# Order of the GpSimd work at the start of each attention phase and at the hand-over from sample attention to the output projection

A Trainium2 kernel in raw Bass, reviewed for correctness before it was run.

## The reference

~~~python
import math
import jax, jax.numpy as jnp
from jax import lax
import numpy as np
D_MODEL = 1024
BATCH = 1
SEQ = 1024
DEPTH = 1
DEC_BATCH = 1
DEC_SEQ = 512
PAST_LEN = 128
HEAD_DIM = 64
NA_HEADS = 8
WG_HEADS = 8
WG_KV_HEADS = 2
WG_GROUP = WG_HEADS // WG_KV_HEADS
NA_WIDTH = NA_HEADS * HEAD_DIM
WG_WIDTH = WG_HEADS * HEAD_DIM
WG_KV_WIDTH = WG_KV_HEADS * HEAD_DIM
MIX_WIDTH = NA_WIDTH + WG_WIDTH
IN_WIDTH = 3 * NA_WIDTH + WG_WIDTH + 2 * WG_KV_WIDTH
D_FF = -(-8 * D_MODEL // (3 * 256)) * 256
GRID_W = 64
NA_WIN_ROWS = 8
NA_WIN_COLS = 16
N_META = 16
WINDOW = 128
BLOCK = 128
T5_BUCKETS = 32
T5_MAX_DIST = 128
EPS = 1e-6
NEG_INF = -1e30
SPLITS = (NA_WIDTH, 2 * NA_WIDTH, 3 * NA_WIDTH, 3 * NA_WIDTH + WG_WIDTH,
          3 * NA_WIDTH + WG_WIDTH + WG_KV_WIDTH)
kernel_name = "hybrid_na_swa_encoder"
def _rmsnorm(x, g):
    xf = x.astype(jnp.float32)
    y = xf * lax.rsqrt(jnp.mean(xf * xf, axis=-1, keepdims=True) + EPS)
    return (y * g.astype(jnp.float32)).astype(x.dtype)
def _t5_bucket(rel):
    half = T5_BUCKETS // 2
    max_exact = half // 2
    ret = jnp.where(rel > 0, half, 0)
    n = jnp.abs(rel)
    nf = jnp.maximum(n, 1).astype(jnp.float32)
    large = max_exact + (jnp.log(nf / max_exact) / math.log(T5_MAX_DIST / max_exact)
                         * (half - max_exact)).astype(jnp.int32)
    large = jnp.minimum(large, half - 1)
    return ret + jnp.where(n < max_exact, n, large)
def _softmax_with_sink(logits, sink):
    s = jnp.broadcast_to(sink, logits.shape[:-1] + (1,))
    p = jax.nn.softmax(jnp.concatenate([logits, s], axis=-1), axis=-1)
    return p[..., :-1]
def _neighbourhood_attn(q, k, v, rpb):
    B, L = q.shape[0], q.shape[1]
    N = L - N_META
    rows = N // GRID_W
    wr = min(NA_WIN_ROWS, rows)
    wc = NA_WIN_COLS
    scale = HEAD_DIM ** -0.5
    qm, km, vm = q[:, :N_META], k[:, :N_META], v[:, :N_META]
    qg = q[:, N_META:].reshape(B, rows, GRID_W, NA_HEADS, HEAD_DIM)
    kg = k[:, N_META:].reshape(B, rows, GRID_W, NA_HEADS, HEAD_DIM)
    vg = v[:, N_META:].reshape(B, rows, GRID_W, NA_HEADS, HEAD_DIM)
    row_start = jnp.clip(jnp.arange(rows) - wr // 2, 0, rows - wr)
    cols = jnp.arange(GRID_W)
    col_start = jnp.clip(cols - wc // 2, 0, GRID_W - wc)
    col_idx = col_start[:, None] + jnp.arange(wc)[None, :]
    dcol = col_idx - cols[:, None]
    rpb32 = rpb.astype(jnp.float32)
    def row_fn(r):
        rs = row_start[r]
        q_r = lax.dynamic_index_in_dim(qg, r, axis=1, keepdims=False)
        k_rows = lax.dynamic_slice_in_dim(kg, rs, wr, axis=1)
        v_rows = lax.dynamic_slice_in_dim(vg, rs, wr, axis=1)
        k_win = k_rows[:, :, col_idx]
        v_win = v_rows[:, :, col_idx]
        drow = rs + jnp.arange(wr) - r
        bias = rpb32[:, drow[None, :, None] + NA_WIN_ROWS - 1,
                     dcol[:, None, :] + NA_WIN_COLS - 1]
        s_win = jnp.einsum('bqhd,bwqchd->bhqwc', q_r, k_win).astype(jnp.float32) * scale + bias[None]
        s_meta = jnp.einsum('bqhd,bmhd->bhqm', q_r, km).astype(jnp.float32) * scale
        logits = jnp.concatenate([s_meta, s_win.reshape(B, NA_HEADS, GRID_W, wr * wc)], axis=-1)
        p = jax.nn.softmax(logits, axis=-1).astype(v.dtype)
        p_meta = p[..., :N_META]
        p_win = p[..., N_META:].reshape(B, NA_HEADS, GRID_W, wr, wc)
        return (jnp.einsum('bhqm,bmhd->bqhd', p_meta, vm)
                + jnp.einsum('bhqwc,bwqchd->bqhd', p_win, v_win))
    out = lax.map(row_fn, jnp.arange(rows))
    out = out.transpose(1, 0, 2, 3, 4).reshape(B, N, NA_WIDTH)
    s_m = jnp.einsum('bmhd,bnhd->bhmn', qm, km).astype(jnp.float32) * scale
    p_m = jax.nn.softmax(s_m, axis=-1).astype(v.dtype)
    out_m = jnp.einsum('bhmn,bnhd->bmhd', p_m, vm).reshape(B, N_META, NA_WIDTH)
    return jnp.concatenate([out_m, out], axis=1)
def _windowed_gqa(q, k, v, t5_table, sink):
    B, L = q.shape[0], q.shape[1]
    N = L - N_META
    nblk = N // BLOCK
    scale = HEAD_DIM ** -0.5
    t5 = t5_table.astype(jnp.float32)
    sink_b = sink.astype(jnp.float32).reshape(WG_KV_HEADS, WG_GROUP, 1, 1)
    qm, km, vm = q[:, :N_META], k[:, :N_META], v[:, :N_META]
    qr, kr, vr = q[:, N_META:], k[:, N_META:], v[:, N_META:]
    qb = qr.reshape(B, nblk, BLOCK, WG_KV_HEADS, WG_GROUP, HEAD_DIM)
    pad = ((0, 0), (BLOCK, BLOCK), (0, 0), (0, 0))
    kp = jnp.pad(kr, pad)
    vp = jnp.pad(vr, pad)
    band_idx = jnp.arange(nblk)[:, None] * BLOCK + jnp.arange(3 * BLOCK)[None, :]
    kb = kp[:, band_idx]
    vb = vp[:, band_idx]
    i = jnp.arange(BLOCK)
    j = jnp.arange(3 * BLOCK)
    rel_band = (j[None, :] - BLOCK) - i[:, None]
    s_idx = jnp.arange(nblk)[:, None, None] * BLOCK - BLOCK + j[None, None, :]
    mask = (s_idx >= 0) & (s_idx < N) & (jnp.abs(rel_band)[None] <= WINDOW)
    bias_band = t5[_t5_bucket(rel_band)].transpose(2, 0, 1).reshape(
        WG_KV_HEADS, WG_GROUP, BLOCK, 3 * BLOCK)
    s_band = jnp.einsum('bnihgd,bnjhd->bnhgij', qb, kb).astype(jnp.float32) * scale + bias_band
    s_band = jnp.where(mask[None, :, None, None], s_band, NEG_INF)
    t_pos = jnp.arange(nblk)[:, None] * BLOCK + i[None, :]
    rel_meta = jnp.arange(N_META)[None, None, :] - (N_META + t_pos[:, :, None])
    bias_meta = t5[_t5_bucket(rel_meta)].transpose(0, 3, 1, 2).reshape(
        nblk, WG_KV_HEADS, WG_GROUP, BLOCK, N_META)
    s_meta = jnp.einsum('bnihgd,bmhd->bnhgim', qb, km).astype(jnp.float32) * scale + bias_meta[None]
    p = _softmax_with_sink(jnp.concatenate([s_meta, s_band], axis=-1), sink_b).astype(v.dtype)
    out = (jnp.einsum('bnhgim,bmhd->bnihgd', p[..., :N_META], vm)
           + jnp.einsum('bnhgij,bnjhd->bnihgd', p[..., N_META:], vb))
    out = out.reshape(B, N, WG_WIDTH)
    qmg = qm.reshape(B, N_META, WG_KV_HEADS, WG_GROUP, HEAD_DIM)
    k_mq = jnp.concatenate([km, kr[:, :BLOCK]], axis=1)
    v_mq = jnp.concatenate([vm, vr[:, :BLOCK]], axis=1)
    qpos = jnp.arange(N_META)
    kpos = jnp.arange(N_META + BLOCK)
    rel_m = kpos[None, :] - qpos[:, None]
    mask_m = (kpos[None, :] < N_META) | (jnp.abs(rel_m) <= WINDOW)
    bias_m = t5[_t5_bucket(rel_m)].transpose(2, 0, 1).reshape(
        WG_KV_HEADS, WG_GROUP, N_META, N_META + BLOCK)
    s_m = jnp.einsum('bmhgd,bjhd->bhgmj', qmg, k_mq).astype(jnp.float32) * scale + bias_m
    s_m = jnp.where(mask_m, s_m, NEG_INF)
    p_m = _softmax_with_sink(s_m, sink_b).astype(v.dtype)
    out_m = jnp.einsum('bhgmj,bjhd->bmhgd', p_m, v_mq).reshape(B, N_META, WG_WIDTH)
    return jnp.concatenate([out_m, out], axis=1)
def _layer(x, t5_table, norm1_g, w_in, qn_a_g, kn_a_g, rpb_a, qn_b_g, kn_b_g, sink_b,
           outn_a_g, outn_b_g, w_out, norm2_g, w_gate, w_up, w_down):
    B, L = x.shape[0], x.shape[1]
    h = _rmsnorm(x, norm1_g)
    proj = h @ w_in
    qa, ka, va, qb, kb, vb = jnp.split(proj, SPLITS, axis=-1)
    qa = _rmsnorm(qa.reshape(B, L, NA_HEADS, HEAD_DIM), qn_a_g)
    ka = _rmsnorm(ka.reshape(B, L, NA_HEADS, HEAD_DIM), kn_a_g)
    va = va.reshape(B, L, NA_HEADS, HEAD_DIM)
    qb = _rmsnorm(qb.reshape(B, L, WG_HEADS, HEAD_DIM), qn_b_g)
    kb = _rmsnorm(kb.reshape(B, L, WG_KV_HEADS, HEAD_DIM), kn_b_g)
    vb = vb.reshape(B, L, WG_KV_HEADS, HEAD_DIM)
    oa = _neighbourhood_attn(qa, ka, va, rpb_a)
    ob = _windowed_gqa(qb, kb, vb, t5_table, sink_b)
    mix = jnp.concatenate([_rmsnorm(oa, outn_a_g), _rmsnorm(ob, outn_b_g)], axis=-1)
    x = x + mix @ w_out
    h = _rmsnorm(x, norm2_g)
    x = x + (jax.nn.silu(h @ w_gate) * (h @ w_up)) @ w_down
    return x
def _encode(x, meta_tokens, t5_table, norm1_g, w_in, qn_a_g, kn_a_g, rpb_a, qn_b_g, kn_b_g,
            sink_b, outn_a_g, outn_b_g, w_out, norm2_g, w_gate, w_up, w_down):
    B = x.shape[0]
    meta = jnp.broadcast_to(meta_tokens[None].astype(x.dtype), (B, N_META, x.shape[-1]))
    h = jnp.concatenate([meta, x], axis=1)
    for l in range(DEPTH):
        h = _layer(h, t5_table, norm1_g[l], w_in[l], qn_a_g[l], kn_a_g[l], rpb_a[l],
                   qn_b_g[l], kn_b_g[l], sink_b[l], outn_a_g[l], outn_b_g[l], w_out[l],
                   norm2_g[l], w_gate[l], w_up[l], w_down[l])
    return h[:, N_META:]
def setup_inputs(seed: int = 0) -> dict:
    key = jax.random.key(seed)
    ks = jax.random.split(key, 20)
    f32 = jnp.float32
    def nrm(k, shape, scale):
        return jax.random.normal(k, shape, f32) * scale
    def gain(k, shape):
        return 1.0 + 0.02 * jax.random.normal(k, shape, f32)
    return {
        "x_prompt": nrm(ks[0], (BATCH, SEQ, D_MODEL), 1.0),
        "x_sample": nrm(ks[1], (DEC_BATCH, DEC_SEQ, D_MODEL), 1.0),
        "meta_tokens": nrm(ks[2], (N_META, D_MODEL), 1.0),
        "t5_table": nrm(ks[3], (T5_BUCKETS, WG_HEADS), 0.1),
        "norm1_g": gain(ks[4], (DEPTH, D_MODEL)),
        "w_in": nrm(ks[5], (DEPTH, D_MODEL, IN_WIDTH), D_MODEL ** -0.5),
        "qn_a_g": gain(ks[6], (DEPTH, HEAD_DIM)),
        "kn_a_g": gain(ks[7], (DEPTH, HEAD_DIM)),
        "rpb_a": nrm(ks[8], (DEPTH, NA_HEADS, 2 * NA_WIN_ROWS - 1, 2 * NA_WIN_COLS - 1), 0.1),
        "qn_b_g": gain(ks[9], (DEPTH, HEAD_DIM)),
        "kn_b_g": gain(ks[10], (DEPTH, HEAD_DIM)),
        "sink_b": nrm(ks[11], (DEPTH, WG_HEADS), 0.5),
        "outn_a_g": gain(ks[12], (DEPTH, NA_WIDTH)),
        "outn_b_g": gain(ks[13], (DEPTH, WG_WIDTH)),
        "w_out": nrm(ks[14], (DEPTH, MIX_WIDTH, D_MODEL), MIX_WIDTH ** -0.5),
        "norm2_g": gain(ks[15], (DEPTH, D_MODEL)),
        "w_gate": nrm(ks[16], (DEPTH, D_MODEL, D_FF), D_MODEL ** -0.5),
        "w_up": nrm(ks[17], (DEPTH, D_MODEL, D_FF), D_MODEL ** -0.5),
        "w_down": nrm(ks[18], (DEPTH, D_FF, D_MODEL), D_FF ** -0.5),
    }
def reference(x_prompt, x_sample, meta_tokens, t5_table, norm1_g, w_in, qn_a_g, kn_a_g, rpb_a,
              qn_b_g, kn_b_g, sink_b, outn_a_g, outn_b_g, w_out, norm2_g, w_gate, w_up, w_down):
    y_prompt = _encode(x_prompt, meta_tokens, t5_table, norm1_g, w_in, qn_a_g, kn_a_g, rpb_a,
                       qn_b_g, kn_b_g, sink_b, outn_a_g, outn_b_g, w_out, norm2_g,
                       w_gate, w_up, w_down)
    y_sample = _encode(x_sample, meta_tokens, t5_table, norm1_g, w_in, qn_a_g, kn_a_g, rpb_a,
                       qn_b_g, kn_b_g, sink_b, outn_a_g, outn_b_g, w_out, norm2_g,
                       w_gate, w_up, w_down)
    return (y_prompt, y_sample)
_drawn_inputs = setup_inputs
def setup_inputs(seed=0):
    import zlib
    import numpy as np
    out = dict(_drawn_inputs(seed))
    spreads = {}
    factors = {'qn_a_g': 4.822,
     'kn_a_g': 5.285,
     'qn_b_g': 4.968,
     'kn_b_g': 4.933,
     'sink_b': 8.0,
     'outn_a_g': 15.765,
     'outn_b_g': 15.586,
     'norm2_g': 5.117,
     't5_table': 3.443,
     'rpb_a': 3.094}
    for name, (base, spread) in spreads.items():
        noise = np.random.default_rng([zlib.crc32(name.encode()), seed]).standard_normal(out[name].shape)
        drawn = base * np.exp(spread * noise) if base else spread * noise
        out[name] = __import__('jax').numpy.asarray(drawn.astype(out[name].dtype))
    for name, factor in factors.items():
        out[name] = (out[name] * factor).astype(out[name].dtype)
    return out
~~~

## The kernel before

This version passed the check below.

Parts that the change does not touch are left out, as marked.

~~~python
from contextlib import ExitStack
import numpy as np
import concourse.bass as bass
from concourse import mybir
F32 = mybir.dt.float32
F32R = mybir.dt.float32r
ALU = mybir.AluOpType
ACT = mybir.ActivationFunctionType
P = 128
D = 1024
KT = D // P
SEG = 512
NSEG = 3
NA = 8
HD = 64
META = 16
FF = 2816
NF = FF // P
GRID = 64
SCALE = HD ** -0.5
EPS = 1e-6
WIN = 384
MK = META + 2
KEYS = MK + WIN
SLOTS = NA + 4
SEG_TILES = SEG // P
GEO = {"prompt": (16, 8), "sample": (8, 16)}
NT = {"prompt": 8, "sample": 4}
SEGS = {"prompt": (0, 1), "sample": (2,)}
PAD_A = 32
LEN_A = 800
LEN_BM = 144
LEN_B = 656
REL_M = 271
REL_B = 767
LEN_T5 = REL_M + REL_B
MASKED = -1e30
PHASES = [("prompt", "A"), ("prompt", "B"), ("sample", "A"), ("sample", "B")]
GROUP = 4
RING = 3
# ... lines 41 to 46 left out
def hybrid_encoder_layer(nc, x_prompt, x_sample, meta_tokens, t5_table, norm1_g, w_in, qn_a_g, kn_a_g,
# ... lines 48 to 52 left out
    BASE, END = 16512, 229344
# ... lines 54 to 186 left out
    line_a_dram = nc.dram_tensor("line_a_dram", [6, NA, LEN_A], F32, kind="Internal").ap()
    line_b_dram = nc.dram_tensor("line_b_dram", [3, NA, LEN_B], F32, kind="Internal").ap()
    table_a = nc.dram_tensor("table_a", [2, 3, NA, P, WIN], F32, kind="Internal").ap()
    table_b = nc.dram_tensor("table_b", [3, NA, P, KEYS], F32, kind="Internal").ap()
    y_dram = nc.dram_tensor("y_dram", [8, P, D], F32, kind="Internal").ap()
    rt_dram = nc.dram_tensor("rt_dram", [16, 16, P], F32, kind="Internal").ap()
    ht_dram = nc.dram_tensor("ht_dram", [P, KT, SEG], F32, kind="Internal").ap()
    with ExitStack() as ctx:
        bank = [ctx.enter_context(nc.psum_tensor(f"bank{i}", [P, 512], F32)) for i in range(8)]
        def sem(name):
            return ctx.enter_context(nc.semaphore(name))
# ... lines 198 to 230 left out
        w_hi = sem("w_hi")
        w_lo = sem("w_lo")
        mm_done = sem("mm_done")
        squared = sem("squared")
# ... lines 235 to 248 left out
        bias_in = [sem(f"bias_in{i}") for i in range(3)]
        bias_ready = sem("bias_ready")
        q_hi = sem("q_hi")
        q_hi_pool = sem("q_hi_pool")
# ... lines 253 to 338 left out
        END_OF = {}
# ... lines 340 to 429 left out
        HEADS = [(a, p, hh) for a in range(4) for p in range(4) for hh in range(2)]
        TILES = {"prompt": (0, 128), "sample": (128, 192)}
        SEQ_OF = {1: "prompt", 2: "sample"}
        HEADS_OF = {"prompt": (0, 16), "sample": (16, 32)}
# ... lines 434 to 438 left out
        class Head:
            def __init__(self, h):
# ... lines 441 to 444 left out
                self.rows, self.cols = GEO[self.seq]
                self.first, self.end = first_tile(h), first_tile(h + 1)
                deep = self.seq == "sample"
                self.ahead = 2 if deep else 1
                self.qs = qs[self.seq][h % (4 if deep else 2)]
                self.q_free = first_tile(max(h - (3 if deep else 1), 16 if deep else 0))
# ... lines 451 to 547 left out
        PASS = NF // 2
        LAST = NSEG * PASS
# ... lines 550 to 556 left out
        X, Y, Z, W = (bank[i][:, 0:2 * P] for i in (0, 1, 2, 3))
        SLOT_BANK = (X, Y, Z, X, W, Z, W)
        SLOT_FRESH = (0, 1, 2, 4, 5)
        A21_OR_S2, S1 = (bank[i][:, :].rearrange("p (k c) -> p k c", c=P) for i in (7, 6))
        S_NEEDED = {1: 4, 2: 3, 4: 2, 5: 4}
        ST_POOL = (0, 3, 4, 5, 6)
        T_NEEDED = {1: 4, 2: 4, 4: 6, 6: 8}
# ... lines 564 to 575 left out
        ORDER = ((1, 1), (0, 1), (1, 0))
        DOWN_BANK = (bank[4], bank[5])
# ... lines 578 to 583 left out
        def _(sp):
# ... lines 585 to 613 left out
            def lay_out_a0(c):
                R, W = GEO["prompt"]
# ... lines 616 to 625 left out
            def weight_loads(g):
                for it in range(1, 9):
# ... lines 628 to 631 left out
                    for slot in range(2):
                        if g or it > 1:
                            sp.wait_ge(w_lo, 18 * g + it * 2 + slot - 1)
                            weight_load(kind, slot, i)
                        if g == 0 and slot == 1 and it > 1:
# ... lines 637 to 645 left out
            with nc.allow_non_contiguous_dma("bias rows of 31 and per-head gains"):
# ... lines 647 to 663 left out
                for slot in range(2):
                    sp.wait_ge(w_lo, slot + 1)
                    weight_load("q", slot, 1)
                later_x(0)
# ... lines 668 to 672 left out
                for q, seq in enumerate(("prompt", "sample")):
                    R, W = GEO[seq]
# ... lines 675 to 699 left out
            def bias_load(h):
                H = Head(h)
                head = H.p * 2 + H.hh
                if H.group == "A":
                    if h % 16 == 0:
                        sp.wait_ge(table_a_out[h // 16], 16 * H.cols)
                    else:
                        wait(sp, bias_ready, max(H.rows_free, h // 16 * 16))
                    for k in range(3):
                        sp.dma_start(H.bias_rows(k), table_a[h // 16][k, head]).then_inc(bias_in[h % 3], 16)
# ... lines 710 to 716 left out
            def double_q(h):
                H = Head(h)
                sp.wait_ge(*q_raised(h))
                sp.dma_start(f32(H.qs[0][H.other, :]), f32(H.qs[0][H.own, :])).then_inc(q_dup[H.hh], 16)
            def store_sums(pair):
                nt = Head(2 * pair).nt
                sp.wait_ge(rt_out, pair + 1)
                sp.dma_start(rt_dram[pair, 0:2 * nt, :], rt_sb[0:2 * nt, :]).then_inc(rt_stored, 16)
            def spread_sums(pair):
                H = Head(2 * pair)
                if pair in (0, 8):
                    sp.wait_ge(k_lo, 10 if pair == 0 else 15)
                sp.wait_ge(o_scaled, H.rinv_free)
                sp.wait_ge(rt_stored, 16 * (pair + 1))
                for hh in range(2):
                    row = rt_dram[pair, hh * H.nt:hh * H.nt + H.nt, :].rearrange("(o t) q -> o (t q)", o=1)
                    sp.dma_start(H.rinv_q()[64 * hh:64 * hh + 64, :], row.broadcast_to((64, H.nt * P))
                                 ).then_inc(rt_spread[pair % 2], 16)
            def lay_out_a1(c):
                R, W = GEO["sample"]
                src = line_a_dram[3, 0:1, PAD_A + (R - 1) * 3 * W - c:][0]
                src = bass.AP(src.tensor, src.offset, [[LEN_A, 3 * NA], [-3 * W, R], [1, WIN]])
                dst = table_a[1].rearrange("k h (r c) j -> (k h) r c j", c=W)[:, :, c, :]
                sp.dma_start(dst, src).then_inc(table_a_out[1], 16)
            def attention_first(seq):
                first = HEADS_OF[seq][0]
                sp.wait_ge(w_lo, 36 if seq == "prompt" else 54)
                sp.dma_start(mask_a[:, :, :], c_mask_a[first // 16]).then_inc(att_const, 16)
                bias_load(first)
            def attention_loads(seq):
                first, end = HEADS_OF[seq]
                ahead = Head(first).ahead
                if ahead == 2:
                    bias_load(first + 1)
                    double_q(first + 2)
                for h in range(first, end):
                    if h + ahead < end:
                        bias_load(h + ahead)
                    if first < h < end - ahead:
                        double_q(h + ahead)
                    if h < 16:
                        lay_out_a1(h)
                    if h % 2 == 0 and h > first:
                        store_sums(h // 2 - 1)
                    if h % 2 == 1 and h > first + 1:
                        spread_sums(h // 2 - 1)
                    if h == 10:
                        sp.wait_ge(bias_ready, 8)
                        first_weights(2)
                    if h in (18, 20):
                        wo_load(2 if h == 18 else 3)
                    if h in (25, 27):
                        sp.wait_ge(bias_ready, 24)
                        wo_load(0 if h == 25 else 1)
                if seq == "prompt":
                    sp.wait_ge(scored, first_tile(end - 1))
                    fetch_turned(0)
                    sp.wait_ge(scored, first_tile(end))
                    fetch_turned(1)
                store_sums(end // 2 - 1)
                spread_sums(end // 2 - 1)
            for slot in range(2):
                sp.wait_ge(w_lo, 17 + slot)
                weight_load("q", slot, 0)
            weight_loads(1)
            attention_first("prompt")
            attention_loads("prompt")
            weight_loads(2)
            attention_first("sample")
            attention_loads("sample")
            gate_cols = w_gate[0].rearrange("(k p) c -> p k c", p=P)
            up_cols = w_up[0].rearrange("(k p) c -> p k c", p=P)
            def ffn_load(raw, cols, s_in, c):
                sp.dma_start(raw[:, :, :], cols[:, :, bass.ds(c * 2 * P, 2 * P)]).then_inc(s_in, 16)
            def ffn_down(pair):
                for j in range(2):
                    sp.dma_start(draw[j][:, :], w_down[0, bass.ds((pair * 2 + j) * P, P), :]).then_inc(down_in, 16)
            def out_tile(t):
                return y_of["prompt"][t * P:(t + 1) * P, :] if t < 8 else y_of["sample"][(t - 8) * P:(t - 7) * P, :]
            def store_y(g):
                for t in range(4):
                    sp.wait_ge(y_add, 8 * (PASS * (g + 1) - 1) + 2 * t + 2)
                    sp.dma_start(out_tile(4 * g + t), y[:, t, :]).then_inc(stored[t], 16)
            def load_y(g):
                for t in range(4):
                    sp.wait_ge(stored[t], 16 * g)
                    sp.dma_start(y[:, t, :], y_dram[4 * g + t - 4]).then_inc(y_again[t], 16)
            def ffn_cycle(c, g, q):
                last = q == PASS - 1 and g == NSEG - 1
                column = 0 if q == PASS - 1 else c - PASS * g + 1
                if not last:
                    sp.wait_ge(st_lo_pool, c * 10 + 5)
                    ffn_load(graw, gate_cols, gate_in, column)
                if q == 1 and g:
                    store_y(g - 1)
                    load_y(g)
                if q != 0 or g:
                    sp.wait_ge(down_lo, c * 2)
                    ffn_down(c - PASS * g)
                if not last:
                    sp.wait_ge(st_lo_pool, c * 10 + 10)
                    ffn_load(uraw, up_cols, up_in, column)
                if q == 0 and g == 0:
                    sp.wait_ge(turned2, 24)
                    for i in (2, 3):
                        sp.wait_ge(y_spilled[i], 32)
                    ffn_down(0)
            sp.wait_ge(o_done, TILES["sample"][1] // GROUP)
            for k in range(4, KT):
                if k == 6:
                    sp.wait_ge(o_scaled, 16)
                wo_load(k)
            sp.dma_start(g2[:, :], norm2_g.broadcast_to((P, D))).then_inc(g2_in, 16)
            x_tiles = [x_of[q].rearrange("(t p) d -> p t d", p=P) for q in ("prompt", "sample")]
            sp.wait_ge(wo_lo, 2)
            sp.dma_start(y[:, 0:4, :], x_tiles[0][:, 0:4, :]).then_inc(y_in[0], 16)
            sp.wait_ge(wo_lo, KT)
            sp.dma_start(y[:, 4:8, :], x_tiles[0][:, 4:8, :]).then_inc(y_in[1], 16)
            sp.dma_start(y[:, 8:12, :], x_tiles[1]).then_inc(y_in[2], 16)
            ffn_load(graw, gate_cols, gate_in, 0)
            for t in range(4, 12):
                sp.wait_ge(mix_add, 2 * t + 2)
                sp.dma_start(y_dram[t - 4], y[:, t, :]).then_inc(y_spilled[(t - 4) // 2], 16)
                if t == 7:
                    sp.wait_ge(y_spilled[0], 32)
                    sp.wait_ge(xn2_done, 6)
                    ffn_load(uraw, up_cols, up_in, 0)
            cycles(sp, ffn_cycle)
            store_y(NSEG - 1)
            for t in range(4):
                sp.wait_ge(stored[t], 16 * NSEG)
        @blk.gpsimd
        def _(pool):
            pool.memset(line_a[:, :], 0.0).then_inc(line_zero, 1)
            def weight_lo(G):
                pool.wait_ge(w_hi, G + 1)
                pool.tensor_tensor(wl[G % 2][:, :, :], wraw[G % 2][:, :, :], f32(wh[G % 2][:, :, :]),
                                   ALU.subtract).then_inc(w_lo, 1)
            def project(g):
                for H in range(18):
                    if H < 16 or g == 0:
                        weight_lo(18 * g + H + 2)
            def raise_q(h):
                H = Head(h)
                pool.wait_ge(scored, H.q_free)
                for src, hi, _ in H.q_parts():
                    op = pool.tensor_copy(hi, src)
                op.then_inc(q_hi_pool, 1)
            def lower_q(h):
                H = Head(h)
                pool.wait_ge(*q_raised(h))
                for src, hi, lo in H.q_parts():
                    op = pool.tensor_tensor(lo, src, f32(hi), ALU.subtract)
                op.then_inc(q_lo, 1)
                pool.wait_ge(q_lo, h + 1)
            def masks(h):
                H = Head(h)
                pool.wait_ge(bias_in[h % 3], bias_count(h))
                if H.bias_free > TILES[H.seq][0]:
                    pool.wait_ge(maxed, H.bias_free)
                if H.group == "B":
                    sinks = sink[:, H.p * 2 + H.hh:H.p * 2 + H.hh + 1]
                    for k in range(3):
                        b_ = H.bias_kind(k, MK)
                        pool.tensor_copy(b_[:, META:META + 1], sinks)
                        op = pool.memset(b_[:, META + 1:MK], MASKED)
                    op.then_inc(bias_ready, 1)
                    return
                for t in (0, 1, H.nt - 1):
                    k, n = kind_of_tile(t, H.nt), len(blocks_of_tile(t, H.nt))
                    b_ = H.bias_of(t)[:, MK:].rearrange("p (k r c) -> p k r c", k=n, c=H.cols)
                    r_ = H.bias_rows(k).rearrange("p (r k c) -> p k r c", k=3, c=H.cols)[:, 0:n]
                    m_ = mask_a[:, k, :].rearrange("p (k r c) -> p k r c", k=3, c=H.cols)[:, 0:n]
                    op = pool.tensor_tensor(b_, r_, m_, ALU.add)
                op.then_inc(bias_ready, 1)
            def meta_values(h):
                H = Head(h)
                wait(pool, o_done, H.bd_free // GROUP)
                for j, src in enumerate((vmh, vml)):
                    v = f32(src[:, H.v_col:H.v_col + HD]).rearrange("p (o d) -> p o d", o=1)
                    own = block[:, GROUP * j:GROUP * j + GROUP].rearrange("p (t o) -> p t o", o=1)
                    op = pool.tensor_tensor(H.bd[:, j], v.broadcast_to((P, GROUP, HD)),
                                            own.broadcast_to((P, GROUP, HD)), ALU.mult)
                op.then_inc(vm_ready, 1)
            def scale_pair(pair):
                pool.wait_ge(rt_spread[pair % 2], 32 * (pair // 2 + 1))
                pool.wait_ge(o_out, first_tile(2 * pair + 2) // GROUP)
                for o, r_ in Head(2 * pair).scale_parts():
                    op = pool.tensor_tensor(o, o, r_, ALU.mult)
                op.then_inc(o_scaled, 1)
            def mix_lo(i, slot):
                waits_apart(pool, (ms_hi, i * 2 + slot + 1))
                pool.tensor_tensor(msl[slot][:, :, :], mix_tile(i, slot), f32(msh[slot][:, :, :]),
                                   ALU.subtract).then_inc(ms_lo, 1)
            def keep_meta(g):
                pool.wait_ge(expd, GROUP * g + GROUP)
                wait(pool, m_turned, g - 1)
                first = GROUP * (g % 2)
                pool.tensor_copy(pmeta[:, g % 2, :].rearrange("p (t m) -> p t m", m=META),
                                 logit[:, first:first + GROUP, 0:META]).then_inc(meta_kept, 1)
            def attention(seq):
                first, end = HEADS_OF[seq]
                ahead = Head(first).ahead
                for h in range(first, first + ahead + 1):
                    pool.wait_ge(w_lo, 36 if seq == "prompt" else 54)
                    lower_q(h)
                pool.wait_ge(att_const, 16 * (first // 16 + 1))
                pool.wait_ge(mm_done, 36 if seq == "prompt" else 54)
                for h in range(first, first + ahead):
                    masks(h)
                meta_values(first)
                for h in range(first, end):
                    H = Head(h)
                    if h > first and seq == "prompt":
                        keep_meta(H.first // GROUP - 1)
                    raised = first < h < end - ahead and q_raised(h + ahead)[0] is q_hi_pool
                    if raised:
                        pool.wait_ge(meta_kept, H.first // GROUP)
                        raise_q(h + ahead)
                        pool.wait_ge(*q_raised(h + ahead))
                    if h + ahead < end:
                        masks(h + ahead)
                    if H.nt > GROUP:
                        keep_meta(H.first // GROUP)
                    if first < h < end - ahead:
                        pool.wait_ge(bias_ready, h + ahead + 1)
                        wait(pool, meta_kept, H.first // GROUP + 1 if H.nt > GROUP else 0)
                        lower_q(h + ahead)
                    if h + 1 < end:
                        meta_values(h + 1)
                    if seq == "prompt" and h % 2 == 0 and h >= 4:
                        scale_pair(h // 2 - 2)
                    if h % 2 == 1 and h // 2 - ahead >= first // 2 and (seq == "sample" or h == end - 1):
                        scale_pair(h // 2 - ahead)
                if seq == "prompt":
                    keep_meta(first_tile(end) // GROUP - 1)
                    pool.wait_ge(p_turned, TILES["prompt"][1])
                    pool.wait_ge(meta_kept, TILES["prompt"][1] // GROUP)
                    for G in (36, 37):
                        weight_lo(G)
                for pair in range(end // 2 - ahead, end // 2):
                    if seq == "sample" and pair == end // 2 - 1:
                        for slot in range(2):
                            mix_lo(0, slot)
                    scale_pair(pair)
            for G in (0, 1):
                weight_lo(G)
            phase_end(pool, END_OF["norm0"])
            for g in (0, 1):
                project(g)
            attention("prompt")
            project(2)
            attention("sample")
            with pool.Fori(1, 6) as i:
                for slot in range(2):
                    mix_lo(i, slot)
            def standing_low(n, raw, i):
                pool.wait_ge(st_hi, n * 7 + i + 1)
                pool.tensor_tensor(stl[:, i, :, :], standing(raw, i), f32(sth[:, i, :, :]), ALU.subtract
                                   ).then_inc(st_lo_pool, 1)
            def down_low(c):
                for j in range(2):
                    pool.wait_ge(down_hi, c * 2 + j + 1)
                    pool.tensor_tensor(dl[j][:, :], draw[j][:, :], f32(dh[j][:, :]), ALU.subtract).then_inc(down_lo, 1)
            def ffn_cycle(c, g, q):
                if q != 0 or g:
                    down_low(c - 1)
                for i in ST_POOL:
                    standing_low(c * 2 + 1, uraw, i)
                if q != PASS - 1 or g != NSEG - 1:
                    for i in ST_POOL:
                        standing_low(c * 2 + 2, graw, i)
            for i in ST_POOL:
                if i == 5:
                    pool.wait_ge(turned2, 22)
                standing_low(0, graw, i)
            cycles(pool, ffn_cycle)
            down_low(LAST - 1)
        @blk.scalar
        def _(act):
            def norm_root(m, rows, x):
                wait(act, ss_done, m)
                act.activation(junk1[0:rows], x, ACT.Square, accum_out=ssq[0:rows, m:m + 1]).then_inc(ss_done, 1)
                act.wait_ge(ss_done, m + 1)
                act.activation(rms[0:rows, m:m + 1], ssq[0:rows, m:m + 1], ACT.Sqrt, bias=eps[0:rows, :],
                               scale=1.0 / D).then_inc(rms_done, 1)
            def norm():
                tiles = norm_tiles()
                def evac(m, rows, c0):
                    for b in range(2):
                        act.wait_ge(turned, 2 * m + b + 1)
                        src = bank[2 * (m % 2) + b][:, 0:4 * rows].rearrange("p (k c) -> p k c", c=rows)
                        act.activation(hth[:, 4 * b:4 * b + 4, c0:c0 + rows], src, ACT.Copy
                                       ).then_inc(turned_hi, 1)
                for m, rows, c0, _ in tiles:
                    act.wait_ge(x_in[m % 3], 16 * (m // 3 + 1))
                    norm_root(m, rows, halves(xt[m % 3][0:rows, :]))
                    if m:
                        evac(*tiles[m - 1][:3])
                    if m in (1, 2):
                        weight_hi(m - 1)
                evac(*tiles[-1][:3])
                phase_end(act, END_OF["norm0"])
            def weight_hi(G):
                act.wait_ge(w_in_sem[G % 2], 16 * (G // 2 + 1))
                act.activation(wh[G % 2][:, :, :], wraw[G % 2][:, :, :], ACT.Copy).then_inc(w_hi, 1)
            def stage_q(h, free):
                H = Head(h)
                if free:
                    act.wait_ge(scored, H.q_free)
                for src, hi, _ in H.q_parts():
                    op = act.activation(hi, src, ACT.Copy)
                op.then_inc(q_hi, 1)
            def split_high(g, k):
                act.activation(hth[:, k, 0:SEG], qm[:, g, k, :], ACT.Copy).then_inc(h_hi, 1)
            def next_weights(g, H):
                if H < 16 or g == 0:
                    weight_hi(18 * g + H + 2)
            def take_out(g, H):
                kind, i, slot = half_step(H)
                us = units(g, kind, slot)
                act.wait_ge(mm_done, 18 * g + H + 1)
                if H >= 2:
                    if is_normed(H - 2):
                        act.wait_ge(normed, normed_of(g, H - 2))
                    else:
                        act.wait_ge(v_turned, value_of(g, H - 2))
                elif g:
                    act.wait_ge(*((normed, 13 * g) if slot == 0 else (v_turned, 5 * g)))
                if is_normed(H):
                    sq = squares(g, kind)[0]
                    for u0, w, b, _ in us:
                        act.activation(raw[slot][:, u0:u0 + w], b[:, 0:w], ACT.Copy)
                        op = act.activation(sq[slot][:, u0:u0 + w], b[:, 0:w], ACT.Square)
                    op.then_inc(squared, 1)
                    next_weights(g, H)
                    return
                n = SEG // len(us)
                for j, (_, _, b, _) in enumerate(us):
                    src, dst = b[:, 0:n], raw[1][:, j * n:(j + 1) * n]
                    if kind == "kv":
                        W, rows = (16 if g == 2 else 8), n // GRID
                        src = src.rearrange("p (r t c) -> p t r c", r=rows, c=W)
                        dst = raw[1][:, 0:SEG].rearrange("p (t r c) -> p t r c", r=8, c=W)
                        dst = dst[:, :, j * rows:(j + 1) * rows, :]
                    op = act.activation(dst, src, ACT.Copy)
                if g == 0:
                    src = us[1][2][:, n:n + META].rearrange("p (o c) -> p o c", o=1)
                    op = act.activation(vtm[:, :].rearrange("p (o c) -> p o c", o=8),
                                        src.broadcast_to((P, 8, META)), ACT.Copy)
                op.then_inc(v_copied, 1)
                next_weights(g, H)
            def root(g, H):
                kind, i, slot = half_step(H)
                rt = squares(g, kind)[1]
                act.wait_ge(mean_done, normed_of(g, H))
                if kind == "q":
                    if H >= 2:
                        act.wait_ge(normed, normed_of(g, H - 2))
                    elif g:
                        wait(act, k_lo, 5 * g)
                else:
                    wait(act, k_lo, value_of(g, H) - 1)
                    act.wait_ge(normed, normed_of(g, H) - 1)
                for u0, w, _, mb in units(g, kind, slot):
                    op = act.activation(rt[slot][:, u0:u0 + w], mb[:, 0:w], ACT.Sqrt, bias=eps[:, :])
                op.then_inc(root_done, 1)
            def value_high(g, H):
                kind, i, _ = half_step(H)
                act.wait_ge(v_turned, value_of(g, H))
                for src, hi, _ in v_dests(g, kind, i):
                    op = act.activation(hi, src, ACT.Copy)
                if g == 0:
                    op = act.activation(vmh[:, (value_of(g, H) - 1) * P:value_of(g, H) * P], bank[5][:, 0:P],
                                        ACT.Copy)
                op.then_inc(v_hi, 1)
            def key_high(g, H):
                kind, i, _ = half_step(H)
                act.wait_ge(normed, normed_of(g, H))
                for x, hi, _, _ in k_parts(g, kind, i):
                    op = act.activation(hi, x, ACT.Copy)
                op.then_inc(k_hi, 1)
            def finish(g, H):
                if is_normed(H):
                    root(g, H)
                else:
                    value_high(g, H)
            def x_root(n):
                act.wait_ge(xs_in[n % 2], 16 * (n // 2 + 1))
                norm_root(5 + n, P, xs[n % 2])
            def x_out(n):
                g, j = divmod(n, 4)
                for b in range(2):
                    act.wait_ge(xs_turned, 2 * n + b + 1)
                    if g and j >= 2:
                        act.wait_ge(ht_out, 32 * (j - 1))
                    dst = qm[:, 1, 4 * b:4 * b + 4, j * P:(j + 1) * P]
                    if g:
                        dst = turned_x[j % 2][:, b, :].rearrange("p (k c) -> p k c", c=P)
                    act.activation(dst, turn_banks(g)[b][:, :].rearrange("p (k c) -> p k c", c=P), ACT.Copy
                                   ).then_inc(staged, 1)
            def project(g):
                for H in range(18):
                    kind, i, slot = half_step(H)
                    if squared_x(g, H) is not None:
                        x_root(squared_x(g, H))
                    take_out(g, H)
                    if g and H == 17:
                        root(g, 16)
                        act.activation(warm[:, :], eps[:, :], ACT.Exp)
                        value_high(g, 17)
                        return
                    if H:
                        finish(g, H - 1)
                    elif g == 1:
                        value_high(0, 17)
                    if g == 0 and H == 16:
                        act.wait_ge(staged, 8)
                        for k in range(KT):
                            if k == 4:
                                key_high(0, 14)
                            if k < KT - 1:
                                act.wait_ge(h_free, k + 1)
                            else:
                                act.wait_ge(mm_done, 18)
                            split_high(1, k)
                    elif H >= 2 and half_step(H - 2)[0] != "q" and slot == 0:
                        key_high(g, H - 2)
                    elif g == 1 and H == 0:
                        key_high(0, 16)
                    if g and H == 16:
                        first = HEADS_OF[SEQ_OF[g]][0]
                        act.wait_ge(k_lo, 5 * g + 4)
                        act.wait_ge(ht_out, 128)
                        for h in range(first, first + Head(first).ahead + 1):
                            stage_q(h, False)
                    if turned_in(g, H) is not None:
                        x_out(turned_in(g, H))
            def exponent(n):
                h, t = where(n)
                x = logit[:, n % (2 * GROUP), 0:Head(h).width(t)]
                act.wait_ge(maxed, n + 1)
                act.activation(x, x, ACT.Exp, bias=negm[:, h % 2, t:t + 1], scale=-1.0,
                               accum_out=lsum[:, h % 2, t:t + 1]).then_inc(expd, 1)
            def raise_p(n):
                h, t = where(n)
# ... lines 1163 to 1188 left out
            def attention(seq):
                first, end = HEADS_OF[seq]
                n0, n1 = TILES[seq]
                ahead = Head(first).ahead
                for n in range(n0, n1 + 8):
                    if seq == "prompt" and n == n1 + 2:
# ... lines 1195 to 1221 left out
                    if n < n1:
                        h, t = where(n)
                        if t == 2 and first < h < end - ahead and q_raised(h + ahead)[0] is q_hi:
                            stage_q(h + ahead, True)
                if seq == "prompt":
                    for k in range(2, KT):
# ... lines 1228 to 1380 left out
        def _(dve):
# ... lines 1382 to 1415 left out
            def first_queries(seq):
# ... lines 1417 to 1420 left out
                for h in (first, first + 1):
                    H = Head(h)
# ... lines 1423 to 1516 left out
            def highest(n):
                h, t = where(n)
                H = Head(h)
                w = H.width(t)
                if t == 0:
                    dve.wait_ge(bias_ready, h + 1)
                if n % GROUP == 0:
                    wait(dve, p_turned, n - GROUP)
# ... lines 1525 to 1552 left out
            def attention(seq):
                n0, n1 = TILES[seq]
                first = HEADS_OF[seq][0]
                dve.wait_ge(mm_done, 36 if seq == "prompt" else 54)
                for h in range(first, first + Head(first).ahead + 1):
                    for k in range(3):
                        b_ = Head(h).bias_kind(k, MK)
# ... lines 1560 to 1801 left out
        def _(pe):
# ... lines 1803 to 1831 left out
            def products(g, H):
                kind, i, slot = half_step(H)
                pe.wait_ge(w_lo, 18 * g + H + 1)
                us = units(g, kind, slot)
                def part(k, u0, w, b):
# ... lines 1837 to 1892 left out
            def scores(n):
                h, t = where(n)
                H = Head(h)
# ... lines 1896 to 1904 left out
                S = bank[n % 2]
# ... lines 1906 to 1921 left out
            def values(duo, b, i, fresh):
                h, t = where(2 * duo)
                H = Head(h)
# ... lines 1925 to 1931 left out
            def meta_products(g):
                h, t = where(g * GROUP)
                H = Head(h)
# ... lines 1935 to 2095 left out
def shape_constants():
# ... lines 2097 to 2102 left out
    for q, seq in enumerate(("prompt", "sample")):
        R, W = GEO[seq]
# ... lines 2105 to 2127 left out
_INS = ["x_prompt", "x_sample", "meta_tokens", "t5_table", "norm1_g", "w_in", "qn_a_g", "kn_a_g", "rpb_a",
        "qn_b_g", "kn_b_g", "sink_b", "outn_a_g", "outn_b_g", "w_out", "norm2_g", "w_gate", "w_up", "w_down"]
_OUTS = [(1, 1024, 1024), (1, 512, 1024)]
def kernel(**inputs):
# ... lines 2132 to 2139 left out
    for name, a in arrays.items():
        args.append(nc.dram_tensor(name, a.shape, mybir.dt.from_np(a.dtype), kind="ExternalInput").ap())
    for i, shape in enumerate(_OUTS):
        args.append(nc.dram_tensor(f"out_{i}", shape, F32, kind="ExternalOutput").ap())
# ... lines 2144 to 2147 left out
~~~

## The change

The change shortens two waits on the GpSimd stream. At the start of attention, the low part of the query for head `first + ahead` is not needed until later, so the first head's bias is built before it and the softmax of that head can start sooner. At the end of sample attention only mix tile (0, 0) is lowered before the last pair of heads is scaled. The low part of tile (0, 1) follows, so `o_scaled` reaches 16 earlier and the last output-projection weights can load.

~~~diff
--- before.py
+++ after.py
@@ -916,14 +916,17 @@
                                  logit[:, first:first + GROUP, 0:META]).then_inc(meta_kept, 1)
             def attention(seq):
                 first, end = HEADS_OF[seq]
                 ahead = Head(first).ahead
-                for h in range(first, first + ahead + 1):
-                    pool.wait_ge(w_lo, 36 if seq == "prompt" else 54)
+                pool.wait_ge(w_lo, 36 if seq == "prompt" else 54)
+                for h in range(first, first + ahead):
                     lower_q(h)
                 pool.wait_ge(att_const, 16 * (first // 16 + 1))
                 pool.wait_ge(mm_done, 36 if seq == "prompt" else 54)
-                for h in range(first, first + ahead):
+                masks(first)
+                pool.wait_ge(bias_ready, first + 1)
+                lower_q(first + ahead)
+                for h in range(first + 1, first + ahead):
                     masks(h)
                 meta_values(first)
                 for h in range(first, end):
                     H = Head(h)
@@ -955,11 +958,12 @@
                     for G in (36, 37):
                         weight_lo(G)
                 for pair in range(end // 2 - ahead, end // 2):
                     if seq == "sample" and pair == end // 2 - 1:
-                        for slot in range(2):
-                            mix_lo(0, slot)
+                        mix_lo(0, 0)
                     scale_pair(pair)
+                    if seq == "sample" and pair == end // 2 - 1:
+                        mix_lo(0, 1)
             for G in (0, 1):
                 weight_lo(G)
             phase_end(pool, END_OF["norm0"])
             for g in (0, 1):
~~~

## The check

The check is the build for the chip, then a run in the instruction-level simulator with its race detector on. The run must end, and the outputs must be finite and agree with the reference within bounds. The ways it can end:

A. it passes
B. a data race: two accesses to the same memory (SBUF, PSUM or DRAM) that nothing orders, a PSUM bank conflict among them
C. a semaphore race: a wait that different increments can meet, or an increment or clear that is not ordered with a wait and can change what the wait sees
D. deadlock or hang: instructions wait on each other for ever, whether the build finds the cycle, the simulator stops, or the run times out
E. NaN or inf turns up in an output or on the way
F. wrong values: finite, but they differ from the reference by more than the check allows
G. a read of memory that was never written or still holds another tile's data, or an access out of bounds
H. the build refuses the kernel: no space, an operand or instruction that the hardware rules do not allow, or a check of the builder such as low-precision accumulation
I. the chip stops the program with an error

## The review, before the run

The diff only touches the GpSimd stream. The questions are therefore which orderings came from the old program order, and whether any new wait closes a cycle.

**Counts, prompt (first 0, ahead 1).** The new order is `lower_q(0)`, `masks(0)`, wait `bias_ready` 1, `lower_q(1)`, then an empty mask loop. `q_lo` goes 1, 2 and `bias_ready` goes 1. The main loop starts with `masks(1)` and its first `lower_q` is for head 2, so no head is skipped or repeated.

**Counts, sample (first 16, ahead 2).** The order is `lower_q(16)`, `lower_q(17)`, `masks(16)`, wait `bias_ready` 17, `lower_q(18)`, `masks(17)`. `q_lo` goes 17, 18, 19, so `pool.wait_ge(q_lo, h + 1)` holds each time. `bias_ready` stands at 16 after prompt and goes 17, 18. Only GpSimd raises either semaphore in the code shown.

**Cycle at the start.** `lower_q(first + ahead)` now sits behind `att_const`, `mm_done` 36 or 54, and `bias_in`.
- `attention_first` on SP waits for `w_lo` and `table_a_out` and never for `q_lo`.
- `mm_done` comes from projection products, whose needed `w_lo` GpSimd has already raised.
- `double_q(18)` waits for `q_raised`, which ACT supplies through `stage_q(h, False)` during projection step 16.
- `bias_load(17)` waits for `bias_ready`, not for a low query.

No path leads back to the moved subtract.

**Buffers of the moved `lower_q`.** It reads the normalised query and the high copy, and writes the low half of the slot. The slot's next owner is ordered by `act.wait_ge(scored, H.q_free)` or its GpSimd twin. For prompt head 3 that is all tiles of head 1 scored; for sample head 22, all of head 18. The main loop already runs `lower_q(h + ahead)` during head `h`, later than the new place, so the consumers must tolerate it. `double_q` reads the same high rows and writes only the other half.

**Earlier `masks(first)`.** It no longer follows `q_raised(first + ahead)`. ACT issues the first `stage_q` calls back to back, so the signal for `first` covers the same earlier ACT work. The bias space keeps its `mm_done`, `att_const` and `bias_in` waits.

**Ordering within GpSimd.** The Trainium skill's GPSIMD Engine Reference says consecutive Pool instructions are not a barrier between the cores. The moved subtract is fenced on both sides: `pool.wait_ge(bias_ready, first + 1)` before it and the `q_lo` wait at its end. The main loop uses the same fence. Hoisting the `w_lo` wait loses nothing, because the count never falls.

**Tail.** The order becomes `scale_pair(14)`, `mix_lo(0, 0)`, `scale_pair(15)`, `mix_lo(0, 1)`, then the `Fori` from 1. `ms_lo` still goes 1, 2, 3 and `o_scaled` still ends at 16. Scale-to-mix and mix-to-scale neighbours existed before. The old code already met `ms_hi` 2 before `scale_pair(15)`, so ACT does not need that scale to raise it.

**Place of least trust.** `scale_pair(15)` waits for `rt_spread[1]` 256 and `o_out` 48. A hang would need PE to consume `ms_lo` 2 before it turns the sums of pair 15, and PE's tail is not shown. SP loads `wo` 6 and 7 only after `sp.wait_ge(o_scaled, 16)`, so PE cannot finish tile (0, 0) before that scale. Attention first, then mixing, is the natural PE order, and tile (0, 1) is then needed only afterwards.

**What `o_scaled` 16 used to imply.** It no longer proves that `mix_lo(0, 1)` is done. SP then loads `wo`, `g2`, `y` and `graw`. These loads start while later mix tiles still use `msh` and `msl`, so they cannot share that space. `mix_tile(0, 1)` holds prompt outputs, and `scale_pair(15)` writes sample outputs.

**Numerics and shapes.** No operand, dtype or address changes, so values and build rules are as before.

Chances: A 0.88, B 0.04, C 0.01, D 0.04, E 0.005, F 0.01, G 0.005, H 0.005, I 0.005.

Forecast: A

## The result

The version passed the check. It also gave the right result on a Trainium2 chip.

## An earlier try

An earlier version of this change failed with a data race:

~~~text
RaceCondition: Serialization hazard (Pool instruction with Q7 core 4 reading SBUF partitions 64-79 then Pool instruction with Q7 core 0 reading SBUF partitions 64-79): the earlier instruction is Pool instruction #47 and engine Pool is only synchronized with Pool instructions through #44 when the current instruction issues; two Q7 cores both reading, or both writing, the same 16 SBUF partitions at the same time can corrupt data and hang the Pool engine (seen on trn2 hardware). Make the Pool engine wait for the earlier instruction's completion before it issues the current one.
Earlier instruction:
I-1042 :  PL TensorTensor out=[dt.float32@bias0_105_set+822:[[1078, 128], [1, 256]]] in=[dt.float32@bias_rows_107_set+768:[[1152, 128], [8, 2], [24, 16], [1, 8]], dt.float32@mask_a_108_set+768:[[1152, 128], [1, 256]]] op=AluOpType.add  update:S[bias_ready]++1
Current instruction:
I-1044 :  PL TensorTensor wait:S[q_hi]>=2 out=[dt.float32r@qs_p1l_100_set+65536:[[1024, 64], [128, 8], [1, 64]]] in=[dt.float32@qm_62_set+786432:[[12288, 64], [8, 8], [64, 8], [1, 8]], dt.float32@qs_p1h_99_set+65536:[[1024, 64], [128, 8], [1, 64]]] op=AluOpType.subtract 
~~~

From that version to this one:

~~~diff
--- before.py
+++ after.py
@@ -917,18 +917,19 @@
             def attention(seq):
                 first, end = HEADS_OF[seq]
                 ahead = Head(first).ahead
                 pool.wait_ge(w_lo, 36 if seq == "prompt" else 54)
                 for h in range(first, first + ahead):
                     lower_q(h)
                 pool.wait_ge(att_const, 16 * (first // 16 + 1))
                 pool.wait_ge(mm_done, 36 if seq == "prompt" else 54)
                 masks(first)
+                pool.wait_ge(bias_ready, first + 1)
                 lower_q(first + ahead)
                 for h in range(first + 1, first + ahead):
                     masks(h)
                 meta_values(first)
                 for h in range(first, end):
                     H = Head(h)
                     if h > first and seq == "prompt":
                         keep_meta(H.first // GROUP - 1)
                     raised = first < h < end - ahead and q_raised(h + ahead)[0] is q_hi_pool
~~~

## Which parts matter

Each of these was run through the same check:

- the change without its part at lines 920 to 921 (from `for h in range(first, first + ahead + 1):`) of the kernel before: failed with a data race ("RaceCondition: Serialization hazard (Pool instruction with Q7 core 0 reading SBUF partitions 64-79 then Pool instruction with Q7 core 4 reading SBUF partitions 64-79): the earlier instruction is Pool instruction #51 and engine Pool is only synchronized with Pool instructions through #49 when the current instruction issues; two Q7 cores both reading, or both writing, the same 16 SBUF partitions at the same time can corrupt data and hang the Pool engine (seen on trn2 hardware). Make the Pool engine wait for the earlier instruction's completion before it is")
- the change without its part at lines 925 to 925 (from `for h in range(first, first + ahead):`) of the kernel before: deadlocked ("DeadlockException: Deadlock detected! / simulate(): machine quiescent with 17 timeline(s) still parked — deadlock: /   core 0 I-1066: parked on SemWait { wait: SyncWait { sync_type: semaphore, id: 169, ant_name: Some("expd"), wait_mode: sem_ge_imm, wait_value: Some(12), wait_reg: None }, receive_overhead_ns: 8 }")
- the change without its part at lines 959 to 962 (from `for slot in range(2):`) of the kernel before: passed the check

## Why

The risky part is the start of GpSimd `attention`. There `lower_q(first + ahead)` was moved behind `masks(first)`.

**Why the fence is needed.** No value passes between these two steps. The earlier try still failed, on two reads. Its message sets the last mask add, 128 partitions wide, against the subtract for head 1. That subtract reads `qm_62_set+786432` with a row of 12288, so it starts at partition 64 and covers 64 partitions. The message puts core 4 on partitions 64-79 for the first instruction and core 0 on the same partitions for the second. Its rule is that two Q7 cores must not both read the same 16 partitions at the same time.

**What orders them now.** The last mask instruction carries `op.then_inc(bias_ready, 1)`, and `pool.wait_ge(bias_ready, first + 1)` stands before the subtract. Only `masks` raises `bias_ready` in the printed code. The count goes 0 to 1 in prompt and 16 to 17 in sample, so an older increment cannot meet the wait. Waiting for `first` alone would be met at once and would restore the unfenced order (not run).

**The fence behind the subtract.** `lower_q` ends with `pool.wait_ge(q_lo, h + 1)`. In prompt `q_lo` goes to 1 and then 2, so head 1 is finished before `meta_values(0)` reads all 128 partitions. In sample it goes 17, 18, 19.

The run without the part at lines 920 to 921 shows how this can fail. The old loop then lowers heads 0 and 1, and the new line lowers head 1 again. The second wait for `q_lo` 2 is already met by the first lowering, so it holds nothing. The reported hazard is the mirror image: core 0 on partitions 64-79, then core 4.

The numbers fit if a prompt `lower_q` is two instructions, an inference because `q_parts` is left out:
- the masks end at #49, the last instruction the engine is synchronised with;
- the repeated lowering is #50 and #51;
- `meta_values(0)` comes next.

**No head left out.** Without the part at line 925, `lower_q(first + ahead)` is never issued. The printed wait is `expd` 12. In the printed code only `keep_meta(2)` gives that value, in prompt trip h = 1.

In GpSimd order, the missing `lower_q(1)` belonged before the loop, and `lower_q(2)` stands after `keep_meta(2)` in the same trip. `keep_meta(2)` waits for the exponents of tiles 8 to 11, which belong to head 1. Those need head 1's scores and so its low query. The wait of `scores` on `q_lo` is in lines left out, so that link is inferred. The next `q_lo` increment sits behind the parked wait.

**The tail.** The order is now `mix_lo(0, 0)`, `scale_pair(15)`, `mix_lo(0, 1)`. `ms_lo` still rises once per tile and `o_scaled` still ends at 16. The old code already had a scaling before a lowering and a lowering before a scaling. The change without this part also passed, so the start does not depend on it.

**Not settled.** The bodies of `scale_parts`, `waits_apart` and PE's tail are left out. That the tail is free of this hazard therefore rests on the passing run and not on a printed line. No run removes the fence in sample alone.

## On a chip

A simulator pass covers only the overlaps its checker models, and real timing of the Q7 cores may differ; this version also gave the right result on a Trainium2 chip, as the stated result says. That unfenced Pool instructions are a real chip matter rests on the tool message, which says the effect was seen on trn2 hardware, and on the Trainium skill's GPSIMD Engine Reference, which says consecutive Pool instructions do not synchronise the cores.

## The review in hindsight

The forecast was right. The deciding step was "The moved subtract is fenced on both sides: `pool.wait_ge(bias_ready, first + 1)` before it and the `q_lo` wait at its end." The runs confirm both fences: the earlier try lacked the first, and the run without lines 920 to 921 made the second ineffective. The count "so no head is skipped or repeated" was another sound step, since the two failing part-runs are exactly a repeated and a skipped lowering.

The weak point is the reason given for the fence. The review rested it on Pool instructions not being a barrier between cores, which is true, but it did not say what could collide. The hazard that the skill page draws from that fact is reading what another core wrote. The moved subtract and the mask adds share no data, so that hazard alone would have made the wait look unnecessary. What the tool reports is two cores reading the same 16 partitions, because one operand covers 128 partitions and the other starts at partition 64. The review did not look at start partitions.

## What to carry to other kernels

When GpSimd instructions are reordered, check each pair of Pool instructions that no completion wait separates, not only direct neighbours, for partition ranges as well as data. Check that each such wait names a count that is not reached until the earlier instruction completes, since a repeated step leaves its closing wait already met. When a step moves from a loop to a line of its own, count that each index is still done exactly once.
